# A change to a kernel

A Trainium2 kernel in raw Bass. Each change is traced through the code before it is run; then its result is given, and at the end why.

## The inputs

From the reference program:

~~~python
D_MODEL = 1024
BATCH = 1
SEQ = 1024
DEPTH = 1
GRID_W = 64
CTX_LEN = 256
HGRN_HEADS = 4
HGRN_KEY = 128
HGRN_VAL = 128
HGRN_KDIM = HGRN_HEADS * HGRN_KEY
HGRN_WIDTH = HGRN_HEADS * HGRN_VAL
CONV_WIDTH = D_MODEL - HGRN_WIDTH
CONV_KERNEL = 31
CONV_PAD = CONV_KERNEL // 2
CHUNK = 64
D_FF = (((8 * D_MODEL + 2) // 3 + 255) // 256) * 256
N_MOD = 6
EPS = 1e-6
F_MIN = 1e-30
PROJ_SIZES = (HGRN_KDIM, HGRN_KDIM, HGRN_KDIM, HGRN_WIDTH, HGRN_WIDTH, CONV_WIDTH, CONV_WIDTH)
D_IN = sum(PROJ_SIZES)
kernel_name = "hybrid_hgrn2_conformer_dit_block"
_drawn_inputs = setup_inputs
def setup_inputs(seed: int = 0) -> dict:
    key = jax.random.key(seed)
    ks = jax.random.split(key, 24)
    f32 = jnp.float32
    nrm = lambda k, shape, s: jax.random.normal(k, shape, f32) * s
    gain = lambda k, shape: 1.0 + 0.05 * jax.random.normal(k, shape, f32)
    return {
        "x": nrm(ks[0], (BATCH, SEQ, D_MODEL), 1.0),
        "c": nrm(ks[1], (BATCH, D_MODEL), 1.0),
        "ctx": nrm(ks[2], (BATCH, CTX_LEN, D_MODEL), 1.0),
        "c_ctx": nrm(ks[3], (D_MODEL,), 1.0),
        "w_mod": nrm(ks[4], (DEPTH, D_MODEL, N_MOD * D_MODEL), 0.5 * D_MODEL ** -0.5),
        "b_mod": nrm(ks[5], (DEPTH, N_MOD * D_MODEL), 0.02),
        "pre_mix_g": gain(ks[6], (DEPTH, D_MODEL)),
        "post_mix_g": gain(ks[7], (DEPTH, D_MODEL)),
        "pre_ffn_g": gain(ks[8], (DEPTH, D_MODEL)),
        "post_ffn_g": gain(ks[9], (DEPTH, D_MODEL)),
        "w_in": nrm(ks[10], (DEPTH, D_MODEL, D_IN), D_MODEL ** -0.5),
        "w_out": nrm(ks[11], (DEPTH, D_MODEL, D_MODEL), D_MODEL ** -0.5),
        "hgrn_lb_fwd": nrm(ks[12], (DEPTH, HGRN_KDIM), 1.0),
        "hgrn_lb_bwd": nrm(ks[13], (DEPTH, HGRN_KDIM), 1.0),
        "hgrn_onorm_g": gain(ks[14], (DEPTH, HGRN_VAL)),
        "conv_dw_w": nrm(ks[15], (DEPTH, CONV_KERNEL, CONV_WIDTH), CONV_KERNEL ** -0.5),
        "conv_dw_b": nrm(ks[16], (DEPTH, CONV_WIDTH), 0.02),
        "conv_ln_g": gain(ks[17], (DEPTH, CONV_WIDTH)),
        "conv_ln_b": nrm(ks[18], (DEPTH, CONV_WIDTH), 0.02),
        "ffn_w_gate": nrm(ks[19], (DEPTH, D_MODEL, D_FF), D_MODEL ** -0.5),
        "ffn_w_up": nrm(ks[20], (DEPTH, D_MODEL, D_FF), D_MODEL ** -0.5),
        "ffn_w_down": nrm(ks[21], (DEPTH, D_FF, D_MODEL), D_FF ** -0.5),
    }
def setup_inputs(seed=0):
    import zlib
    import numpy as np
    out = dict(_drawn_inputs(seed))
    spreads = {}
    factors = {'ctx': 8.0,
     'c_ctx': 8.0,
     'post_mix_g': 3.716,
     'pre_ffn_g': 2.999,
     'post_ffn_g': 3.787,
     'hgrn_onorm_g': 5.134,
     'conv_dw_b': 7.192,
     'conv_ln_g': 4.607,
     'conv_ln_b': 21.7}
    for name, (base, spread) in spreads.items():
        noise = np.random.default_rng([zlib.crc32(name.encode()), seed]).standard_normal(out[name].shape)
        drawn = base * np.exp(spread * noise) if base else spread * noise
        out[name] = __import__('jax').numpy.asarray(drawn.astype(out[name].dtype))
    for name, factor in factors.items():
        out[name] = (out[name] * factor).astype(out[name].dtype)
    return out
~~~

## The kernel

This version passes the check below. Parts that the changes do not touch are left out, as marked.

~~~python
from contextlib import ExitStack
import numpy as np
import concourse.bass as bass
from concourse import mybir
F32 = mybir.dt.float32
F32R = mybir.dt.float32r
U8 = mybir.dt.uint8
ALU = mybir.AluOpType
ACT = mybir.ActivationFunctionType
P = 128
DM = 1024
KT = DM // P
SEQ = 1024
CTX = 256
TOK = CTX + SEQ
XT, CT = SEQ // P, CTX // P
NT = XT + CT
HEADS = 4
GRID = 64
ROWS = SEQ // GRID
TAPS = 31
PAD = TAPS // 2
DFF = 2816
FT = DFF // P
EPS = 1e-6
F_MIN = 1e-30
BANK = 512
LEVELS = 7
TORD = list(range(CT, NT)) + list(range(CT))
GROUPS = [range(0, 4), range(4, 8), range(8, 10)]
XBANK = [0, 1, 2, 4, 6, 3, 5, 7] + [3 + r % 5 for r in range(16)]
R_C, R_CC, R_BM, R_PREM, R_PREF, R_POSTM, R_POSTF, R_LBF, R_LBB, R_DWB, R_LNG, R_LNB, R_ON = (
    0, 8, 16, 64, 72, 80, 88, 96, 100, 104, 108, 112, 116)
NVEC = 117
TILES = [("b", 3072), ("a", 2560), ("ff", 512), ("fb", 1024), ("q", 0), ("g", 2048), ("v", 1536)]
NTILE = len(TILES)
UNITS = [(p, kind, n) for p, (kind, _) in enumerate(TILES)
         for n in range(3 if kind in ("ff", "fb", "v") else 2)]
UNITS.insert(-1, (NTILE - 1, "vt", 0))
UNITS += [(NTILE - 1, "vt", 1), (NTILE - 1, "vt", 2)]
NUNIT = len(UNITS)
GRING = 3
GEMM_BY = ["dve" if k in ("g", "a") else "act" for _, k, _ in UNITS]
SCAN = 3
USES = [("level", l, hf) for l in range(LEVELS + 1) for hf in range(2)]
_scan = [[("turn", g, d) for d in range(2)] for g in range(SCAN)], [[("outer", g, d) for d in range(2)] for g in range(SCAN)]
USES += _scan[0][0]
for _g in range(SCAN):
    USES += _scan[1][_g]
    if _g + 1 < SCAN:
        USES += _scan[0][_g + 1]
USES += [("o", 0, 0), ("o", 1, 0), ("ssq", 0, 0), ("rb", 0, 0), ("rb", 1, 0)]
NUSE = len(USES)
LRING, LBASE = 5, 3
USE_BY = ["act" if u[0] in ("turn", "ssq") or u[:2] == ("level", 0) else "dve" for u in USES]
def ordinal(by, i):
    return by[:i].count(by[i])
def ring_wait(by, ring, i):
    n = len(by)
    j = i - ring if i >= ring else max(k for k in range(n) if k % ring == i % ring)
    return by[j], ordinal(by, j), 0 if i >= ring else 1
LEVEL_AT = [0, 1, 2, 3, 4, 5, 6, 7]
TURN_AT, OUTER_AT = 8, 9
OUT_AT = 12
PE_STEPS = [[] for _ in UNITS]
for _i, _u in enumerate(USES):
    _at = {"level": LEVEL_AT[_u[1] % 8], "turn": TURN_AT + _u[1], "outer": OUTER_AT + _u[1], "o": OUT_AT,
           "ssq": OUT_AT + 1, "rb": OUT_AT + 2}[_u[0]]
    PE_STEPS[_at].append(_i)
CHUNKS_FIRST = [3, 3, 2, 2, 2, 2, 2]
CHUNK_LATE = [(0, 1), (1, 0), (1, 1), (2, 1)]
NLATE = len(CHUNK_LATE)
TAPS_FIRST = [0, 0, 0, 0, 2, 2, 2, 2, 2, 2, 3, 3, 3, 3, 2, 2, 2, 0, 0, 0]
TAPS_AFTER = [0, 0, 0, 0, 1, 1, 1, 1, 3, 2, 4, 1, 6, 3, 3, 3, 0, 1, 0, 0]
assert sum(TAPS_FIRST) == sum(TAPS_AFTER) == TAPS - 1
assert sum(CHUNKS_FIRST) == 2 * KT and 2 * NLATE == KT
WO_ORDER = [0, 1, 2, 4, 5, 6, 7, 3]
CAT_ORDER = [(k, hf) for hf in range(2) for k in range(4, 8)]
EARLY = [0, 1, 2]
PARTS = [(t, n) for t in (4, 5, 0, 1, 2, 3, 6, 7) for n in range(2)]
PART_STEPS = {2: 3, 3: 2, 4: 1, 5: 1, 6: 2, 7: 4, 8: 3}
TAIL, TAIL_AT = [("sum", 0), ("sum", 1)], [0, 0]
NORM_AT = {4: ("var", 0), 5: ("rb", 0), 9: ("var", 1), 10: ("rb", 1)}
for _u in range(2, OUT_AT + 2):
    _n = sum(v for k, v in PART_STEPS.items() if k < _u)
    _at = [NORM_AT[_u]] if _u in NORM_AT else []
    _at += [("part",) + p for p in PARTS[_n:_n + PART_STEPS.get(_u, 0)]]
    _at += {OUT_AT: [("gate", 0), ("gate", 1)]}.get(_u, [])
    _at += {9: [("rest", 0, 0), ("rest", 0, 1)], 10: [("rest", 1, 0), ("rest", 1, 1)],
            11: [("rest", 2, 0)], OUT_AT + 1: [("rest", 2, 1)]}.get(_u, [])
    TAIL += _at
    TAIL_AT += [_u] * len(_at)
TAIL_BY = ["held" if u == ("sum", 1) else "dve" if u[0] in ("sum", "rb", "rest") else "act" for u in TAIL]
TAIL_BANK = [0, 2]
for _u in TAIL_AT[2:]:
    TAIL_BANK.append(1 - (len(TAIL_BANK) % 2) if _u < 8 else (len(TAIL_BANK) + 2) % 3)
LAST_EARLY = TAIL.index(("part",) + PARTS[-1])
def taps_after(after, u):
    return range(sum(after[:u]), sum(after[:u + 1]))
N_GACT, N_GDVE = GEMM_BY.count("act"), GEMM_BY.count("dve")
N_UACT, N_UDVE = USE_BY.count("act"), USE_BY.count("dve")
NK = LEVELS + 1
NSTATE = 2 * 3 * SCAN
BODY_STEPS = 41
NGROUP = FT // 2
def scan_chunk(d, n):
    if d == 0:
        return n
    return CT - 1 - n if n < CT else NT - 1 - (n - CT)
def last_unit(p):
    return max(u for u, (q, kind, _) in enumerate(UNITS) if q == p and kind != "vt")
def kernel_program(nc, x, ctx, w_mod, w_in, w_out, ffn_w_gate, ffn_w_up, ffn_w_down,
                   conv_dw_w, vectors, ident_in, masks_in, out):
    with ExitStack() as es:
        free = [(nc.sbuf_base + 31) // 32 * 32]
        spot = {}
        def sb(name, shape, dt=F32, offset=None):
            if offset is None:
                offset = free[0]
                free[0] += (int(np.prod(shape[1:])) * (1 if dt == U8 else 4) + 31) // 32 * 32
            spot[name] = offset
            return nc.alloc_sbuf_tensor_at(name, shape, dt, offset=offset)
        RAW = 3
        def align(to):
            free[0] = (free[0] + to - 1) // to * to
        def slots(name, places, dt=F32R):
            return [sb(f"{name}{'abcdef'[i]}", [P, 2, DM], dt, offset=o) for i, o in enumerate(places)]
        align(512)
        RAW0 = free[0]
        RING = [RAW0, RAW0 + 8192, RAW0 + 16384]
        ring = slots("ring", RING)
        ring_in = slots("ringin", RING, F32)
        free[0] = RAW0 + 28672
        ident = sb("ident", [P, P])
        masks = sb("masks", [P, LEVELS, P], U8)
        vec = sb("vec", [P, NVEC])
        taps = sb("taps", [P, 4, TAPS])
        mod = sb("mod", [P, 6, KT, 2])
        gain = sb("gain", [P, KT, 2])
        gain2 = sb("gain2", [P, KT])
        gate = sb("gate", [P, 2, KT])
        silc = sb("silc", [P, KT, 32])
        sel = sb("sel", [P, 2, 2])
        silt = sb("silt", [P, 2, KT])
        lb = sb("lb", [P, 3, 8])
        lbt = sb("lbt", [P, 3, 8])
        ones = sb("ones", [P, P])
        eps = sb("eps", [P, 1])
        ss = sb("ss", [P, 2, NT])
        rr = sb("rr", [P, 2, NT])
        hss = sb("hss", [P, 2, XT])
        lss = sb("lss", [P, 2, XT])
        align(512)
        hT = sb("hT", [P, 2, KT, TOK], F32R)
        A0 = spot["hT"]
        cat = sb("cat", [P, 8, SEQ])
        W0 = free[0]
        F = sb("F", [P, 2, TOK])
        K = sb("K", [P, 2, TOK])
        Q = sb("Q", [P, 2, SEQ])
        qraw = sb("qraw", [P, SEQ])
        T = sb("T", [P, 2, TOK // 2])
        V = sb("V", [P, NT, P])
        AT = sb("AT", [P, SEQ])
        S = sb("S", [P, 2, XT, P])
        KC = sb("KC", [P, SEQ], offset=spot["S"])
        KTok = sb("KTok", [P, 2, 3, P])
        free[0] += 1024
        conv_u = sb("conv_u", [P, SEQ])
        assert free[0] <= nc.sbuf_usable_end, (free[0], nc.sbuf_usable_end)
        xst = sb("xst", [P, NT, DM], offset=W0)
        xfull = sb("xfull", [P, 4, BANK], offset=W0 + 40960)
        vrow = sb("vrow", [P, P], offset=W0 + 49152)
        trow = sb("trow", [P, 4 * P], offset=W0 + 49152 + 512)
        junk = sb("junk", [P, DM], offset=W0 + 49152 + 2560)
        mask32 = sb("mask32", [P, LEVELS, P], offset=W0 + 49152 + 2560 + 4096)
        mraw = sb("mraw", [P, KT, DM], offset=spot["cat"])
        mrow = sb("mrow", [P, 2, BANK], offset=A0 + 32768)
        macc = sb("macc", [P, 2, DM], offset=spot["K"])
        vT = sb("vT", [P, 2, BANK], offset=RAW0 + RAW * 2 * DM * 4)
        diag = sb("diag", [P, 8, P], offset=RAW0 + RAW * 2 * DM * 4)
        arena = sb("arena", [P, 28 * DM], offset=A0)
        cat_hi_t = sb("cathi", [P, 8, DM], F32R, offset=A0)
        cat_lo_t = sb("catlo", [P, 8, DM], F32R, offset=spot["cat"])
        sig_t = sb("sigt", [P, 8, DM], offset=A0)
        WO_AT = {0: A0 + 32768, 1: A0 + 40960, 2: A0 + 49152, 3: A0 + 49152, 4: A0 + 57344, 5: A0 + 65536,
                 6: A0 + 73728, 7: RAW0 + 20480}
        wo_t = [sb(f"wo{k}", [P, 2, DM], F32R, offset=WO_AT[k]) for k in range(KT)]
        wo_in = [sb(f"woin{k}", [P, 2, DM], offset=WO_AT[k]) for k in range(KT)]
        PART_AT = [spot["conv_u"]] + [RAW0 + 4096 * i for i in range(5)] + [W0, W0 + 4096]
        part = [sb(f"part{t}", [P, DM], offset=PART_AT[t]) for t in range(XT)]
        mixt = sb("mixt", [P, DM], offset=W0 + 43008)
        x2t = sb("x2t", [P, KT, P], offset=W0 + 47104)
        Gb = sb("Gb", [P, DM], offset=W0 + 51200)
        junkm = sb("junkm", [P, DM], offset=W0 + 55296)
        row_acc = sb("rowacc", [P, DM], offset=W0 + 47104)
        row_raw = [sb(f"rowraw{i}", [P, DM], offset=o) for i, o in enumerate((W0 + 55296, spot["conv_u"]))]
        h2f = sb("h2f", [P, KT, P], offset=spot["conv_u"])
        h2Ta = sb("h2Ta", [P, 2, KT, BANK], F32R, offset=W0 + 10240)
        SLOTS = [A0 + 32768, A0 + 40960, RAW0, RAW0 + 8192, RAW0 + 16384, W0]
        slot = [sb(f"slot{i}", [P, 2, DM], F32R, offset=o) for i, o in enumerate(SLOTS)]
        slot_raw = [sb(f"slotraw{i}", [P, 2, DM], offset=o) for i, o in enumerate(SLOTS)]
        mid = sb("mid", [P, 2, 2, 2, SEQ], F32R, offset=A0 + 49152)
        mid32 = sb("mid32", [P, 2, BANK], offset=W0 + 43008)
        sgm = sb("sgm", [P, 2, BANK], offset=RAW0 + 24576)
        xres = sb("xres", [P, XT, DM], offset=W0 + 10240)
        junk2 = sb("junk2", [P, DM], offset=RAW0)
        yg = sb("yg", [P, 2, DM], offset=RAW0 + 8192)
        def h2T(hf, q, k):
            if hf == 0:
                return h2Ta[:, q, k, :]
            return (cat_hi_t if q == 0 else cat_lo_t)[:, k, 0:BANK]
        def h2_block(t, q):
            sl = slice((t % 4) * P, (t % 4 + 1) * P)
            return h2Ta[:, q, :, sl] if t < 4 else (cat_hi_t if q == 0 else cat_lo_t)[:, :, sl]
        def y_half(t, hf):
            return view(arena, t * DM + BANK + hf * 20 * DM, [(1, BANK)])
        def y_row(t):
            return view(arena, t * DM + BANK, [(20 * DM, 2), (1, BANK)])
        def halves(a):
            return a.rearrange("p (h n) -> p h n", h=2)
        def last(n):
            return isinstance(n, int) and n == NGROUP - 1
        def down_slot(n, j):
            return j if last(n) else 4 + j
        def gu_at(n, pos):
            if isinstance(n, int) and n == 0:
                return pos % 2, pos // 2, [0, 4, 2, 0][pos]
            return pos // 2, pos % 2, 2 * (pos % 2)
        bank = [es.enter_context(nc.psum_tensor(f"bank{i}", [P, BANK], F32)) for i in range(8)]
        x1_dram = nc.dram_tensor("x1_scratch", [SEQ, DM], F32, kind="Internal").ap()
        def sem(name):
            return es.enter_context(nc.semaphore(name))
        small_in = sem("small_in")
        x_in = [sem(f"x_in{i}") for i in range(NT)]
        mod_in = [sem(f"mod_in{i}") for i in range(KT)]
        raw_in = [sem(f"raw_in{i}") for i in range(RAW)]
        x1_in = [sem(f"x1_in{i}") for i in range(3)]
        x1_store = [sem(f"x1_store{i}") for i in range(3)]
        res_in = [sem(f"res_in{i}") for i in range(XT)]
        slot_in = [sem(f"slot_in{i}") for i in range(6)]
        wo_sem = [sem(f"wo_in{i}") for i in range(KT)]
        out_done = [sem(f"out_done{i}") for i in range(XT)]
        pe_cols, cols_done, sil_sig, lb_exp = sem("pe_cols"), sem("cols_done"), sem("sil_sig"), sem("lb_exp")
        mod_full, mod_row, mod_turned, mod_done = (sem("mod_full"), sem("mod_row"), sem("mod_turned"),
                                                   sem("mod_done"))
        chunk_in, mod_used = [sem(f"chunk_in{i}") for i in range(6)], sem("mod_used")
        x_root, xn_ready, xp_full = sem("x_root"), sem("xn_ready"), sem("xp_full")
        x_hi, x_full = sem("x_hi"), sem("x_full")
        lo_dve, lo_pool, late_in = sem("lo_dve"), sem("lo_pool"), sem("late_in")
        row_in, gate_ready = [sem(f"row_in{i}") for i in range(2)], sem("gate_ready")
        w_hi, w_lo = sem("w_hi"), sem("w_lo")
        gemm_full, gemm_act, gemm_dve, g_sig = sem("gemm_full"), sem("gemm_act"), sem("gemm_dve"), sem("g_sig")
        use_full, use_act, use_dve = sem("use_full"), sem("use_act"), sem("use_dve")
        k_ready, kc_ready, q_ready, k_sum = sem("k_ready"), sem("kc_ready"), sem("q_ready"), sem("k_sum")
        state_done, sq_ready, rs_ready, conv_done = sem("state_done"), sem("sq_ready"), sem("rs_ready"), sem("conv_done")
        tail_full, tail_act, tail_dve = sem("tail_full"), sem("tail_act"), sem("tail_dve")
        ln_centred, ln_square, ln_sum = sem("ln_centred"), sem("ln_square"), sem("ln_sum")
        ln_root, ln_rstd, ln_normed, ln_sig, ln_out = (sem("ln_root"), sem("ln_rstd"), sem("ln_normed"),
                                                       sem("ln_sig"), sem("ln_out"))
        cat_hi, cat_lo, o_hi, o_lo = sem("cat_hi"), sem("cat_lo"), sem("o_hi"), sem("o_lo")
        last_hi, last_lo, mix_sum = sem("last_hi"), sem("last_lo"), sem("mix_sum")
        g_full, g_done = sem("g_full"), sem("g_done")
        mix_full, mix_root, mix_done, x1_root = sem("mix_full"), sem("mix_root"), sem("mix_done"), sem("x1_root")
        h2_used = sem("h2_used")
        x2_ready, h2_full, h2_free, h2_hi, h2_lo = (sem("x2_ready"), sem("h2_full"), sem("h2_free"),
                                                    sem("h2_hi"), sem("h2_lo"))
        f_hi, f_lo, split_free = sem("f_hi"), sem("f_lo"), sem("split_free")
        gu_full, gu_sig, gu_free, mid_hi, mid_lo = (sem("gu_full"), sem("gu_sig"), sem("gu_free"),
                                                    sem("mid_hi"), sem("mid_lo"))
        down_full, down_free, gu_part = sem("down_full"), sem("down_free"), sem("gu_part")
        y_root, y_gated, y_done = sem("y_root"), sem("y_gated"), sem("y_done")
        dve_step, act_step = sem("dve_step"), sem("act_step")
        class Steps:
            def __init__(self, eng, s):
                self.eng, self.s, self.base, self.n = eng, s, 0, 0
            def __call__(self, ins):
                self.n += 1
                ins.then_inc(self.s, 1)
                return self.n
            def wait(self, n=None):
                self.eng.wait_ge(self.s, self.base + (self.n if n is None else n))
        def view(t, offset, dims):
            a = t[:]
            return bass.AP(a.tensor, a.offset + offset, [list(a.ap[0])] + [list(d) for d in dims])
        def first(s):
            return isinstance(s, int) and s == 0
        def cat_tile(i):
            return cat[:, bass.ds(i, 1), :].rearrange("p o n -> p (o n)")
        def tap_views(h, n):
            k = n + (n >= PAD)
            t0, t1 = max(0, PAD - k), GRID - max(0, k - PAD)
            out = cat_tile(h + 4).rearrange("p (r c) -> p r c", c=GRID)[:, :, t0:t1]
            src = conv_u[:].rearrange("p (r c) -> p r c", c=GRID)[:, :, t0 + k - PAD:t1 + k - PAD]
            return out, src, tap_weight(h, k)
        def tap_weight(h, k):
            return (taps[:, h, k:k + 1] if isinstance(h, int) else
                    taps[:, bass.ds(h, 1), k:k + 1].rearrange("p o n -> p (o n)"))
        xf = x.rearrange("b (t p) d -> (b t) p d", p=P)
        cf = ctx.rearrange("b (t p) d -> (b t) p d", p=P)
        outf = out.rearrange("b (t p) d -> (b t) p d", p=P)
        wm = w_mod.rearrange("l (k p) (m n) -> (l m) k p n", p=P, m=6)
        win = w_in.rearrange("l (k p) n -> (l p) k n", p=P)
        wo = w_out.rearrange("l (k p) n -> (l k) p n", p=P)
        wg = ffn_w_gate.rearrange("l (k p) n -> (l p) k n", p=P)
        wu = ffn_w_up.rearrange("l (k p) n -> (l p) k n", p=P)
        wd = ffn_w_down.rearrange("l (k p) n -> (l k) p n", p=P)
        MODS = [1, 0, 2, 3, 4, 5]
        CHUNK_AT = [1, 2, 5, 6, 7]
        NCH = len(CHUNK_AT)
        SLOT = [0, 1, 2, 0, 1, 2, 1]
        SLOT_TILES = [[p for p in range(NTILE) if SLOT[p] == r] for r in range(RAW)]
        def head_fill(s, p):
            mine = SLOT_TILES[SLOT[p]]
            return s * len(mine) + (mine.index(p) + 1)
        def ffn_rounds(eng, body):
            body(0, 0)
            body(1, 1)
            with eng.Fori(0, (NGROUP - 3) // 2) as r:
                body(r * 2 + 2, 0)
                body(r * 2 + 3, 1)
            body(NGROUP - 1, (NGROUP - 1) % 2)
        def gu_no(n, j):
            return j if first(n) else n * 6 + (j - 2)
        def down_no(n, j):
            if last(n):
                return 6 * NGROUP - 2 + j
            return n * 6 + (8 + j)
        def x_part(i):
            g, k = i // KT, i % KT
            t0, n = TORD[GROUPS[g][0]] * P, len(GROUPS[g]) * P
            a = 1 if g == 2 else 0
            return (slice(t0, t0 + n), bank[XBANK[i]][:, 0:n], xfull[:, i % 4, 0:n],
                    gain[:, k, a:a + 1], mod[:, 0, k, a:a + 1])
        block = es.enter_context(nc.Block())
        @block.sync
        def _(sp):
            sp.dma_start(vrow[0:NVEC, :], vectors).then_inc(small_in, 16)
            sp.dma_start(trow[0:TAPS, :], conv_dw_w.rearrange("l t n -> (l t) n")).then_inc(small_in, 16)
            sp.dma_start(ident[:], ident_in).then_inc(small_in, 16)
            sp.dma_start(mask32[:], masks_in).then_inc(small_in, 16)
            def load_x(t):
                n = TORD[t]
                sp.dma_start(xst[:, t, :], cf[n] if n < CT else xf[n - CT]).then_inc(x_in[t], 16)
            def load_mod(n):
                for k in range(KT):
                    if n:
                        sp.wait_ge(mod_full, (n - 1) * KT + k + 1)
                    sp.dma_start(mraw[:, k, :], wm[MODS[n], k]).then_inc(mod_in[k], 16)
            def load_chunk(c):
                if c < NCH:
                    sp.wait_ge(mod_full, 2 * KT)
                else:
                    sp.wait_ge(mod_used, c - NCH + 2)
                sp.dma_start(mraw[:, CHUNK_AT[c % NCH], :], wm[MODS[2 + c // KT], c % KT]).then_inc(chunk_in[c % NCH], 16)
            def load_tile(s, p):
                col = (s - 1) * P + (P + TILES[p][1])
                mine = SLOT_TILES[SLOT[p]]
                k = mine.index(p)
                if k:
                    sp.wait_ge(gemm_full, s * NUNIT + (last_unit(mine[k - 1]) + 1))
                elif not first(s):
                    sp.wait_ge(gemm_full, s * NUNIT + (last_unit(mine[-1]) + 1 - NUNIT))
                sp.dma_start(ring_in[SLOT[p]][:, 1, :].rearrange("p (k n) -> p k n", k=KT),
                             win[:, :, bass.ds(col, P)]).then_inc(raw_in[SLOT[p]], 16)
            def load_late(s, k):
                sp.wait_ge(mod_used, s * NLATE + (2 * KT + 1 - NLATE + k))
                sp.dma_start(mraw[:, 7, :].rearrange("p (o n) -> p o n", o=1),
                             wm[4, bass.ds(sp.snap(s * NLATE + (k - NLATE)), 1)].rearrange("o p n -> p o n")
                             ).then_inc(late_in, 16)
            def load_row(k):
                if k < 2:
                    sp.wait_ge(h2_lo if k else x1_root, XT)
                else:
                    sp.wait_ge(mod_used, 3 * KT + k)
                sp.dma_start(row_raw[k % 2][:], wm[5, k]).then_inc(row_in[k % 2], 16)
            load_mod(0)
            for t in range(4):
                load_x(t)
            load_tile(0, 0)
            load_mod(1)
            load_tile(0, 1)
            for t in range(4, NT):
                load_x(t)
            load_tile(0, 2)
            for c in range(2 * KT):
                if c in (11, 15):
                    load_tile(0, c // 4 + 1)
                load_chunk(c)
            load_tile(0, 5)
            load_tile(1, 0)
            load_tile(0, 6)
            with sp.Fori(1, HEADS - 1) as s:
                load_tile(s, 1)
                load_tile(s, 2)
                for k in range(2):
                    load_late(s, k)
                load_tile(s, 3)
                for k in range(2, NLATE):
                    load_late(s, k)
                for p in range(4, NTILE):
                    load_tile(s, p)
                load_tile(s + 1, 0)
            for p in range(1, NTILE):
                load_tile(HEADS - 1, p)
            sp.wait_ge(gemm_full, HEADS * NUNIT)
            for k in WO_ORDER[:-1]:
                sp.dma_start(wo_in[k][:, 1, :], wo[k]).then_inc(wo_sem[k], 16)
            def load_ffn(i, n, kind):
                row = n * 2 + int(kind[1])
                at = row if kind[0] == "d" else row * P
                at = at if isinstance(at, int) else sp.snap(at)
                if kind[0] == "d":
                    sp.dma_start(slot_raw[i][:, 1, :].rearrange("p (o n) -> p o n", o=1),
                                 wd[bass.ds(at, 1)].rearrange("o p n -> p o n")).then_inc(slot_in[i], 16)
                else:
                    w = wg if kind[0] == "g" else wu
                    sp.dma_start(slot_raw[i][:, 1, :].rearrange("p (k n) -> p k n", k=KT),
                                 w[:, :, bass.ds(at, P)]).then_inc(slot_in[i], 16)
            GU = ["g0", "u0", "g1", "u1"]
            sp.wait_ge(tail_full, LAST_EARLY + 1)
            sp.dma_start(wo_in[3][:, 1, :], wo[3]).then_inc(wo_sem[3], 16)
            for j in range(2):
                load_ffn(j, 0, GU[j])
            for t in range(XT + 2):
                if t < XT:
                    if t >= 3:
                        sp.wait_ge(x1_store[t % 3], 16 * (t // 3))
                        sp.wait_ge(x2_ready, t - 2)
                    sp.dma_start(y_row(t % 3), halves(xf[t])).then_inc(x1_in[t % 3], 16)
                if t >= 2:
                    sp.wait_ge(mix_done, t - 1)
                    sp.dma_start(halves(x1_dram[(t - 2) * P:(t - 1) * P, :]),
                                 y_row((t - 2) % 3)).then_inc(x1_store[(t - 2) % 3], 16)
                if t == 4:
                    load_ffn(2, 0, GU[2])
                if t == 5:
                    sp.wait_ge(mix_done, 5)
                    load_ffn(3, 0, GU[3])
            sp.wait_ge(mix_full, 2 * XT)
            for j in range(2):
                load_ffn(4 + j, 0, f"d{j}")
            def round_loads(n, par):
                if isinstance(n, int) and n == 1:
                    for k in range(KT):
                        load_row(k)
                if not last(n):
                    for j in range(4):
                        sp.wait_ge(gu_full, n * 8 + (j + 5 if first(n) else 4 * (j // 2) + 3 + j % 2))
                        load_ffn(j, n + 1, GU[j])
                else:
                    sp.wait_ge(gu_full, n * 8 + 4)
                    for j in range(2):
                        load_ffn(j, n, f"d{j}")
                if not first(n) and not last(n):
                    sp.wait_ge(down_full, n * 16)
                    for j in range(2):
                        load_ffn(4 + j, n, f"d{j}")
            ffn_rounds(sp, round_loads)
            for t in range(3):
                sp.wait_ge(x1_store[t], 16 * len(range(t, XT, 3)))
            sp.wait_ge(gu_full, 8 * NGROUP)
            for t in range(XT):
                sp.dma_start(xres[:, t, :], x1_dram[t * P:(t + 1) * P, :]).then_inc(res_in[t], 16)
            for t in range(XT - 1):
                sp.wait_ge(y_done, t + 1)
                sp.dma_start(outf[t], xres[:, t, :]).then_inc(out_done[t], 16)
            for hf in range(2):
                sl = slice(hf * BANK, (hf + 1) * BANK)
                sp.wait_ge(y_done, XT + hf)
                sp.dma_start(outf[XT - 1][:, sl], xres[:, XT - 1, sl]).then_inc(out_done[XT - 1], 16)
            for t in range(XT - 1):
                sp.wait_ge(out_done[t], 16)
            sp.wait_ge(out_done[XT - 1], 32)
        @block.tensor
        def _(pe):
            def mm(o, l, r, start, stop):
                return pe.matmul(o, l, r, start=start, stop=stop, skip_group_check=True)
            def product(o, a, b, start, stop):
                mm(o, a[0], b[0], start, False)
                mm(o, a[0], b[1], False, False)
                return mm(o, a[1], b[0], False, stop)
            pe.wait_ge(small_in, 16 * 4)
            pe.transpose(bank[0][:, 0:NVEC], vrow[0:NVEC, :], ident[0:NVEC, 0:NVEC]).then_inc(pe_cols, 1)
            for j in range(4):
                ins = pe.transpose(bank[1][:, j * TAPS:(j + 1) * TAPS], trow[0:TAPS, j * P:(j + 1) * P],
                                   ident[0:TAPS, 0:TAPS])
            ins.then_inc(pe_cols, 1)
            def mod_step(n, k):
                b0, bt = LBASE + 2 * n, 7
                if k < KT:
                    pe.wait_ge(mod_in[k], 16 * (n + 1))
                    for q in range(2):
                        g = 32 * (2 * (k % 2) + q)
                        ins = mm(bank[b0][g:g + 32, :], silc[:, k, :], mraw[:, k, q * BANK:(q + 1) * BANK],
                                 k < 2, k >= KT - 2)
                    ins.then_inc(mod_full, 1)
                else:
                    pe.wait_ge(mod_row, n + 1)
                    if n:
                        pe.wait_ge(mod_done, n)
                    for j in range(KT):
                        c0 = n * 2 * KT + 2 * j
                        ins = mm(bank[bt][:, c0:c0 + 2], mrow[:, n % 2, (j % 4) * P:(j % 4 + 1) * P], sel[:, j // 4, :], True, True)
                    ins.then_inc(mod_turned, 1)
            def mod_sum(n, src, out):
                pe.wait_ge(mod_used, (n - 1) * KT + 1)
                for j in range(KT):
                    ins = mm(out[:, j:j + 1], src[:, j * P:(j + 1) * P], ones[:, 0:1], True, True)
                ins.then_inc(mod_turned, 1)
            def turn_x(i):
                g, k = i // KT, i % KT
                if k == 0:
                    pe.wait_ge(xn_ready, GROUPS[g][-1] + 1)
                if i == 5:
                    pe.wait_ge(mod_done, 2)
                earlier = [j for j in range(i) if XBANK[j] == XBANK[i]]
                if earlier:
                    pe.wait_ge(x_hi, earlier[-1] + 1)
                    pe.wait_ge(x_full, earlier[-1] + 1)
                for c, t in enumerate(GROUPS[g]):
                    ins = mm(bank[XBANK[i]][:, c * P:(c + 1) * P], xst[:, t, k * P:(k + 1) * P], diag[:, t % 8, :],
                             True, True)
                ins.then_inc(xp_full, 1)
            pe.wait_ge(cols_done, 2)
            for k in range(KT + 1):
                mod_step(0, k)
            for k in range(KT + 1):
                mod_step(1, k)
                if k == 3:
                    for i in range(5):
                        turn_x(i)
            def wait_bank(by, ring, i, s, act_sem, dve_sem):
                who, k, ago = ring_wait(by, ring, i)
                n = by.count(who)
                pe.wait_ge(act_sem if who == "act" else dve_sem, s * n + ((1 - ago) * n + k + 1))
            def project(s, u):
                p, kind, n = UNITS[u]
                b = bank[u % GRING]
                if n == 0 and kind != "vt":
                    pe.wait_ge(w_lo, s * NTILE + (p + 1))
                wait_bank(GEMM_BY, GRING, u, s, gemm_act, gemm_dve)
                def w(k):
                    return [ring[SLOT[p]][:, q, k * P:(k + 1) * P] for q in range(2)]
                if kind == "vt":
                    v = UNITS.index((p, "v", n))
                    pe.wait_ge(gemm_act, s * N_GACT + (N_GACT + ordinal(GEMM_BY, v) + 1))
                    for t in range(min(4, NT - 4 * n)):
                        ins = pe.transpose(b[:, t * P:(t + 1) * P], vT[:, n % 2, t * P:(t + 1) * P], ident[:])
                else:
                    t0 = n * BANK if kind in ("ff", "fb", "v") else CTX + n * BANK
                    wd_ = min(BANK, TOK - t0)
                    for k in range(KT):
                        if first(s) and u in (0, 1, 4):
                            i = (u + 1) // 2 * KT + k
                            pe.wait_ge(lo_pool if i % 2 else lo_dve, i // 2 + 1)
                        ins = product(b[:, 0:wd_], w(k), [hT[:, q, k, t0:t0 + wd_] for q in range(2)],
                                      k == 0, k == KT - 1)
                ins.then_inc(gemm_full, 1)
            def use(h, i):
                kind, a1, a2 = USES[i]
                b = bank[LBASE + i % LRING]
                wait_bank(USE_BY, LRING, i, h, use_act, use_dve)
                if isinstance(h, int) and h == HEADS - 2 and i == LRING - 1:
                    pe.wait_ge(mod_done, 5)
                if kind == "level":
                    l, hf = a1, a2
                    if hf == 0 and l == 0:
                        pe.wait_ge(k_sum, h + 1)
                    elif hf == 0:
                        pe.wait_ge(kc_ready, h * LEVELS + l)
                        pe.wait_ge(q_ready, h * NK + l)
                    for cc in range(4):
                        ch = hf * 4 + cc
                        o = b[:, cc * P:(cc + 1) * P]
                        if l == 0:
                            ins = mm(o, AT[:, ch * P:(ch + 1) * P], qraw[:, ch * P:(ch + 1) * P], True, True)
                        else:
                            bs = 1 << (l - 1)
                            q = view(Q, ch * P, [(2 * bs, P // (2 * bs)), (SEQ + bs, 2), (1, bs)])
                            ins = mm(o, KC[:, ch * P:(ch + 1) * P], q, True, True)
                elif kind == "turn":
                    if a1 == 0 and a2 == 0:
                        pe.wait_ge(k_ready, h * NK + NK)
                    for j in range(3):
                        ch = scan_chunk(a2, 3 * a1 + j)
                        ins = pe.transpose(b[:, j * P:(j + 1) * P], K[:, a2, ch * P:(ch + 1) * P], ident[:])
                elif kind == "outer":
                    if a2 == 0:
                        if a1 == 0:
                            pe.wait_ge(gemm_act, h * N_GACT + 2 * N_GACT)
                        pe.wait_ge(use_act, h * N_UACT + (N_UACT + 2 + 2 * a1 + 2))
                    for j in range(3):
                        ch = scan_chunk(a2, 3 * a1 + j)
                        ins = mm(b[:, j * P:(j + 1) * P], KTok[:, a2, j, :], V[:, ch, :], True, True)
                elif kind == "o":
                    if a1 == 0:
                        pe.wait_ge(state_done, h * NSTATE + NSTATE)
                        pe.wait_ge(q_ready, h * NK + NK)
                        pe.wait_ge(use_dve, h * N_UDVE + (N_UDVE + 2 * LEVELS))
                    for cc in range(4):
                        ch = a1 * 4 + cc
# ... lines 603 to 627 left out
            def pe_step(s):
                for u in range(NUNIT):
                    project(s, u)
                    for i in PE_STEPS[u]:
                        use(s - 1, i)
                    if u == 0 and isinstance(s, int):
                        wait_bank(USE_BY, LRING, LRING - 1, s - 1, use_act, use_dve)
                        mod_sum(4, cat[:, 3], bank[LBASE + LRING - 1])
# ... lines 636 to 675 left out
            def mix_step(b, t, n, k, start, stop):
                return product(b[:], [c[:, k, t * P:(t + 1) * P] for c in (cat_hi_t, cat_lo_t)],
                               [wo_t[k][:, q, n * BANK:(n + 1) * BANK] for q in range(2)], start, stop)
# ... lines 679 to 684 left out
            def gate_rows():
                pe.wait_ge(gate_ready, 1)
                for j in range(KT):
                    ins = mm(bank[6 + j // 4][:, (j % 4) * P:(j % 4 + 1) * P], view(gate, KT + j, [(0, P)]),
                             ident[:], True, True)
                ins.then_inc(g_full, 1)
# ... lines 691 to 708 left out
            def turn2(t):
                pe.wait_ge(x2_ready, t + 1)
                for half in range(2):
                    if t >= 1:
                        pe.wait_ge(h2_used if half else h2_free, t)
                    for k in range(4):
                        ins = pe.transpose(bank[6 + half][:, k * P:(k + 1) * P], x2t[:, half * 4 + k, :], ident[:])
                    ins.then_inc(h2_full, 1)
# ... lines 717 to 748 left out
                def part(i, n, fi, start, stop):
                    t, hf = i // 2, i % 2
                    return product(bank[(4 + i) % 8][:], [mid[:, n % 2, fi, q, t * P:(t + 1) * P] for q in range(2)],
                                   [slot[down_slot(n, fi)][:, q, hf * BANK:(hf + 1) * BANK] for q in range(2)],
                                   start, stop)
# ... lines 754 to 789 left out
        def _(act):
# ... lines 791 to 797 left out
            def x_rms(t):
                act.wait_ge(x_in[t], 16)
                if step.n:
                    step.wait()
                step(act.activation(junk[:], xst[:, t, :], ACT.Square, accum_out=ss[:, 0, t:t + 1]))
                step.wait()
                act.activation(ss[:, 1, t:t + 1], ss[:, 0, t:t + 1], ACT.Sqrt, bias=eps[:], scale=1.0 / DM).then_inc(x_root, 1)
            def mod_rows(n):
                act.wait_ge(mod_full, KT * (n + 1))
                act.activation(mrow[:, n % 2, :], bank[LBASE + 2 * n][:], ACT.Copy).then_inc(mod_row, 1)
            act.sem_inc(gemm_act, N_GACT)
            act.sem_inc(use_act, N_UACT)
            def head_hi(s, p):
                act.wait_ge(raw_in[SLOT[p]], head_fill(s, p) * 16)
                act.activation(ring[SLOT[p]][:, 0], ring_in[SLOT[p]][:, 1], ACT.Copy).then_inc(w_hi, 1)
            def part_hi(i):
                sl, src, _, scale, shift = x_part(i)
                act.wait_ge(mod_done, 2)
                act.wait_ge(xp_full, i + 1)
                act.activation(hT[:, 0, i % KT, sl], src, ACT.Identity, scale=scale, bias=shift).then_inc(x_hi, 1)
# ... lines 818 to 862 left out
            def level_keys(h, l):
                bs = 1 << (l - 1)
                act.wait_ge(k_ready, h * NK + l)
                if l > 1:
                    act.wait_ge(use_full, h * NUSE + 2 * l)
                act.activation(view(KC, 0, [(2 * bs, SEQ // (2 * bs)), (bs, 2), (1, bs)]),
                               view(K, CTX, [(2 * bs, SEQ // (2 * bs)), (TOK + bs, 2), (1, bs)]),
                               ACT.Copy).then_inc(kc_ready, 1)
# ... lines 871 to 888 left out
            def act_body(s, gemm, rec, more):
                for u in range(NUNIT):
                    p, _, n = UNITS[u]
                    if u == 0 and not first(s):
                        head_hi(s, 1)
                    if u == last_unit(NTILE - 2):
                        head_hi(s, NTILE - 1)
                    evac(s, u)
                    if u == last_unit(NTILE - 2) + 2 and more:
                        head_hi(s + 1, 0)
                    if n == 0 and 1 <= p < NTILE - 1 and p != NTILE - 2:
                        head_hi(s, p + 1)
                    if rec:
# ... lines 902 to 911 left out
            def wo_hi(i):
                k = WO_ORDER[i]
                act.wait_ge(wo_sem[k], 16)
                act.activation(wo_t[k][:, 0], wo_in[k][:, 1], ACT.Copy).then_inc(o_hi, 1)
            def cat_parts(k, hf=None):
                sl = slice(0, SEQ) if hf is None else slice(hf * BANK, (hf + 1) * BANK)
                act.activation(cat_hi_t[:, k, sl], cat[:, k, sl], ACT.Copy).then_inc(cat_hi if k != 3 else last_hi, 1)
            def squares(hf):
                for j in range(4):
                    sl = slice(hf * BANK, (hf + 1) * BANK)
                    act.wait_ge(ln_centred, 4 * hf + j + 1)
                    act.activation(sig_t[:, 4 + j, sl], cat[:, 4 + j, sl], ACT.Square).then_inc(ln_square, 1)
            def ln_roots(hf):
                i = TAIL.index(("var", hf))
                cols = slice(4 * hf, 4 * hf + 4)
                act.wait_ge(tail_full, i + 1)
                act.activation(lss[:, 0, cols], bank[TAIL_BANK[i]][:, cols], ACT.Sqrt, bias=eps[:],
                               scale=1.0 / BANK).then_inc(tail_act, 1)
            def swish_sig(hf, js=range(4)):
                for j in js:
                    sl = slice(hf * BANK, (hf + 1) * BANK)
                    g, b = vec[:, R_LNG + j:R_LNG + j + 1], vec[:, R_LNB + j:R_LNB + j + 1]
                    act.wait_ge(ln_normed, 4 * hf + j + 1)
                    act.activation(sig_t[:, 4 + j, sl], cat[:, 4 + j, sl], ACT.Sigmoid, scale=g, bias=b)
                    act.activation(cat[:, 4 + j, sl], cat[:, 4 + j, sl], ACT.Identity, scale=g, bias=b).then_inc(ln_sig, 1)
            def ln_parts(hf):
                for j in range(4):
                    act.wait_ge(ln_out, 4 * hf + j + 1)
                    cat_parts(4 + j, hf)
            def tail_take(i):
                u = TAIL[i]
                act.wait_ge(tail_full, i + 1)
                if u[0] == "gate":
                    out = Gb[:, u[1] * BANK:(u[1] + 1) * BANK]
                else:
                    out = part[u[1]][:, u[2] * BANK:(u[2] + 1) * BANK]
                act.activation(out, bank[TAIL_BANK[i]][:], ACT.Copy).then_inc(tail_act, 1)
            def takes(*kinds):
                for i, u in enumerate(TAIL):
                    if u in kinds:
                        tail_take(i)
            def rec_act(u):
                for i in PE_STEPS[u]:
                    act_use(HEADS - 1, i)
                if u in LEVEL_AT[:-1]:
                    level_keys(HEADS - 1, LEVEL_AT.index(u) + 1)
# ... lines 958 to 962 left out
            def parts_of(u, a=0, b=None):
                n = sum(v for k, v in PART_STEPS.items() if k < u)
                for p in PARTS[n:n + PART_STEPS[u]][a:b]:
                    tail_take(TAIL.index(("part",) + p))
# ... lines 967 to 1013 left out
            def mix_root_(t):
                act.wait_ge(mix_sum, 2 * t + 2)
                step(act.activation(junkm[:], part[t][:], ACT.Square, accum_out=ss[:, 1, t:t + 1]))
                step.wait()
                act.activation(rr[:, 1, t:t + 1], ss[:, 1, t:t + 1], ACT.Sqrt, bias=eps[:],
                               scale=1.0 / DM).then_inc(mix_root, 1)
            def x1_root_(t):
                act.wait_ge(mix_done, t + 1)
                step(act.activation(halves(junkm[:]), y_row(t % 3), ACT.Square, accum_out=ss[:, 0, t:t + 1]))
                step.wait()
                act.activation(rr[:, 0, t:t + 1], ss[:, 0, t:t + 1], ACT.Sqrt, bias=eps[:],
                               scale=1.0 / DM).then_inc(x1_root, 1)
# ... lines 1026 to 1036 left out
            def gu_hi(n, j):
                act.wait_ge(slot_in[j], n * 16 + 16)
                act.activation(slot[j][:, 0], slot_raw[j][:, 1], ACT.Copy).then_inc(f_hi, 1)
            def down_hi(n, j):
                i = down_slot(n, j)
                act.wait_ge(slot_in[i], n * 16 + (32 if last(n) else 16))
                act.activation(slot[i][:, 0], slot_raw[i][:, 1], ACT.Copy).then_inc(f_hi, 1)
# ... lines 1044 to 1108 left out
        def _(pool):
            def lo_part(lo, full, hi):
                return pool.tensor_tensor(lo, full, hi.bitcast(F32), ALU.subtract)
            def head_lo(s, p):
                pool.wait_ge(w_hi, s * NTILE + (p + 1))
                lo_part(ring[SLOT[p]][:, 1], ring_in[SLOT[p]][:, 1], ring[SLOT[p]][:, 0]).then_inc(w_lo, 1)
            for g in range(3):
                if g < 2:
                    head_lo(0, g)
                for i in range(g * KT + 1, (g + 1) * KT, 2):
                    sl, _, full, _, _ = x_part(i)
                    pool.wait_ge(x_full, i + 1)
                    lo_part(hT[:, 1, i % KT, sl], full, hT[:, 0, i % KT, sl]).then_inc(lo_pool, 1)
            for p in range(2, NTILE):
                head_lo(0, p)
            with pool.Fori(1, HEADS) as s:
                for p in range(NTILE):
                    head_lo(s, p)
            def wo_lo(i):
                k = WO_ORDER[i]
                pool.wait_ge(o_hi, i + 1)
                lo_part(wo_t[k][:, 1], wo_in[k][:, 1], wo_t[k][:, 0]).then_inc(o_lo, 1)
            def cat_low(i):
                k, hf = (i, None) if i < len(EARLY) else CAT_ORDER[i - len(EARLY)]
                sl = slice(0, SEQ) if hf is None else slice(hf * BANK, (hf + 1) * BANK)
                pool.wait_ge(cat_hi, i + 1)
                lo_part(cat_lo_t[:, k, sl], cat[:, k, sl], cat_hi_t[:, k, sl]).then_inc(cat_lo, 1)
# ... lines 1136 to 1140 left out
            def ffn_lo(no, i):
                pool.wait_ge(f_hi, no + 1)
                lo_part(slot[i][:, 1], slot_raw[i][:, 1], slot[i][:, 0]).then_inc(f_lo, 1)
# ... lines 1144 to 1148 left out
            def pool_round(n, par):
                if not first(n):
                    for j in range(2):
                        ffn_lo(down_no(n - 1, j), 4 + j)
                if not last(n):
                    for j in range(4):
                        ffn_lo(gu_no(n + 1, j), j)
# ... lines 1156 to 1159 left out
        def _(dve):
# ... lines 1161 to 1188 left out
            def norm_x(t):
                dve.wait_ge(x_root, t + 1)
                step(dve.reciprocal(rr[:, 0, t:t + 1], ss[:, 1, t:t + 1]))
                step.wait()
                if t >= 8:
                    dve.wait_ge(xp_full, KT)
                dve.tensor_scalar(diag[:, t % 8, :], ident[:], rr[:, 0, t:t + 1], None, ALU.mult).then_inc(xn_ready, 1)
# ... lines 1196 to 1217 left out
            def late_chunk(s, k):
                dve.wait_ge(late_in, s * (16 * NLATE) + 16 * (k + 1 - NLATE))
                dve.wait_ge(mod_used, s * NLATE + (2 * KT + 1 - NLATE + k))
                w = silc[:, bass.ds(s * NLATE + (k - NLATE), 1), 0:1].rearrange("p o n -> p (o n)")
                dve.scalar_tensor_tensor(cat[:, 3], mraw[:, 7, :], w, cat[:, 3], ALU.mult, ALU.add).then_inc(mod_used, 1)
            def row_chunk(k):
# ... lines 1224 to 1241 left out
            def part_full(i):
                _, src, full, scale, shift = x_part(i)
                dve.wait_ge(x_hi, i + 1)
                if i >= 4 and i % 2:
                    dve.wait_ge(lo_pool, (i - 4) // 2 + 1)
                elif i >= 4:
                    dve.wait_ge(lo_dve, (i - 4) // 2 + 1)
                dve.tensor_scalar(full, src, scale, shift, ALU.mult, ALU.add).then_inc(x_full, 1)
            def part_lo(i):
                sl, _, full, _, _ = x_part(i)
                dve.wait_ge(x_full, i + 1)
                dve.tensor_tensor(hT[:, 1, i % KT, sl], full, hT[:, 0, i % KT, sl].bitcast(F32),
                                  ALU.subtract).then_inc(lo_dve, 1)
# ... lines 1255 to 1282 left out
            def conv_start(h):
                dve.wait_ge(gemm_dve, h * N_GDVE + N_GDVE + 2)
                c = cat_tile(h + 4)
                bias = vec[:, bass.ds(h + R_DWB, 1)]
                conv_last[0] = step(dve.tensor_scalar(c, conv_u[:], tap_weight(h, PAD), bias, ALU.mult, ALU.add))
            def conv_tap(h, n):
                out, src, w = tap_views(h, n)
                step.wait(conv_last[0])
                conv_last[0] = step(dve.scalar_tensor_tensor(out, src, w, out, ALU.mult, ALU.add))
            def conv_end():
                step.wait(conv_last[0])
                dve.sem_inc(conv_done, 1)
# ... lines 1295 to 1407 left out
            def dve_body(s, rec, taps, more):
                for u in range(NUNIT):
                    take(s, u)
                    if rec:
                        rec_step(s - 1, u, 0)
                        if more and (u, 0) in CHUNK_LATE:
                            late_chunk(s, CHUNK_LATE.index((u, 0)))
                    if UNITS[u][1:] == ("a", 1):
                        conv_start(s)
                    for n in taps_after(taps, u):
                        conv_tap(s, n)
                    if rec:
                        rec_step(s - 1, u, 1)
                        if u == 1 and not more:
                            mod_take(4, bank[LBASE + LRING - 1])
                        if more and (u, 1) in CHUNK_LATE:
                            late_chunk(s, CHUNK_LATE.index((u, 1)))
                    else:
                        for c in taps_after(CHUNKS_FIRST, u):
# ... lines 1427 to 1449 left out
            def sum_squares(hf):
                sl = slice(hf * BANK, (hf + 1) * BANK)
                dve.wait_ge(ln_square, 4 * hf + 4)
                step(dve.tensor_tensor(sig_t[:, 4:6, sl], sig_t[:, 4:6, sl], sig_t[:, 6:8, sl], ALU.add))
                step.wait()
                dve.tensor_tensor(sig_t[:, 4, sl], sig_t[:, 4, sl], sig_t[:, 5, sl], ALU.add).then_inc(ln_sum, 1)
            def rstds(hf):
                cols = slice(4 * hf, 4 * hf + 4)
                dve.wait_ge(tail_act, ordinal(TAIL_BY, TAIL.index(("var", hf))) + 1)
                dve.reciprocal(lss[:, 1, cols], lss[:, 0, cols]).then_inc(ln_rstd, 1)
# ... lines 1460 to 1467 left out
            def swish(hf):
                for j in range(4):
                    sl = slice(hf * BANK, (hf + 1) * BANK)
                    dve.wait_ge(ln_sig, 4 * hf + j + 1)
                    dve.tensor_tensor(cat[:, 4 + j, sl], cat[:, 4 + j, sl], sig_t[:, 4 + j, sl], ALU.mult).then_inc(ln_out, 1)
            def early_cat(k):
                dve.wait_ge(cat_hi, k + 1)
                dve.tensor_tensor(cat_lo_t[:, k], cat[:, k], cat_hi_t[:, k].bitcast(F32), ALU.subtract).then_inc(cat_lo, 1)
            def early_wo(i):
                k = WO_ORDER[i]
                dve.wait_ge(o_hi, i + 1)
                dve.tensor_tensor(wo_t[k][:, 1], wo_in[k][:, 1], wo_t[k][:, 0].bitcast(F32), ALU.subtract).then_inc(o_lo, 1)
            def first_half_lo():
                for i in range(len(EARLY), len(EARLY) + 4):
                    k, hf = CAT_ORDER[i - len(EARLY)]
                    sl = slice(hf * BANK, (hf + 1) * BANK)
                    dve.wait_ge(cat_hi, i + 1)
                    dve.tensor_tensor(cat_lo_t[:, k, sl], cat[:, k, sl], cat_hi_t[:, k, sl].bitcast(F32),
                                      ALU.subtract).then_inc(cat_lo, 1)
            def rest(t, n):
                i = TAIL.index(("rest", t, n))
                out = part[t][:, n * BANK:(n + 1) * BANK]
                dve.wait_ge(tail_full, i + 1)
                dve.wait_ge(tail_act, ordinal(TAIL_BY, TAIL.index(("part", t, n))) + 1)
                dve.tensor_tensor(out, bank[TAIL_BANK[i]][:], out, ALU.add).then_inc(tail_dve, 1)
# ... lines 1493 to 1547 left out
            def x1(t):
                dve.wait_ge(mix_root, t + 1)
                step(dve.reciprocal(rr[:, 1, t:t + 1], rr[:, 1, t:t + 1]))
                step.wait()
                dve.wait_ge(x1_in[t % 3], 16 * (t // 3 + 1))
                dve.scalar_tensor_tensor(y_row(t % 3), halves(mixt[:]), rr[:, 1, t:t + 1], y_row(t % 3),
                                         ALU.mult, ALU.add).then_inc(mix_done, 1)
# ... lines 1555 to 1659 left out
MATRICES = ["x", "ctx", "w_mod", "w_in", "w_out", "ffn_w_gate", "ffn_w_up", "ffn_w_down", "conv_dw_w"]
VECTORS = ["c", "c_ctx", "b_mod", "pre_mix_g", "pre_ffn_g", "post_mix_g", "post_ffn_g", "hgrn_lb_fwd",
           "hgrn_lb_bwd", "conv_dw_b", "conv_ln_g", "conv_ln_b", "hgrn_onorm_g"]
def shape_constants():
    i = np.arange(P)
    xor = i[:, None] ^ i[None, :]
    masks = np.stack([(xor >= 1 << l) & (xor < 2 << l) for l in range(LEVELS)], 1).astype(np.float32)
    return {"ident": np.eye(P, dtype=np.float32), "masks": masks}
def lay_out(inputs):
    arrays = {f"in_{n}": np.ascontiguousarray(inputs[n]) for n in MATRICES}
    arrays["vectors"] = np.concatenate([np.reshape(inputs[n], (-1, P)) for n in VECTORS])
    arrays.update(shape_constants())
    return arrays
def kernel(**inputs):
# ... lines 1674 to 1677 left out
    args = [nc.dram_tensor(n, list(a.shape), mybir.dt.from_np(a.dtype), kind="ExternalInput").ap()
            for n, a in arrays.items()]
    args.append(nc.dram_tensor("out", [1, SEQ, DM], F32, kind="ExternalOutput").ap())
# ... lines 1681 to 1683 left out
~~~

## The check

Each version is built for the chip and then run in the instruction-level simulator with its race detector on. The run must end, and the outputs must be finite and agree with the reference within bounds. A version can fail by a data race, a semaphore race, a deadlock, NaN or inf, wrong values, a read of memory that it has not written, or a refusal by the build. The simulator fills memory that was never written with NaN and refuses most reads of bytes that still belong to an earlier tile.

## Change 1, to the kernel above

~~~diff
--- before.py
+++ after.py
@@ -68,7 +68,7 @@
            "ssq": OUT_AT + 1, "rb": OUT_AT + 2}[_u[0]]
     PE_STEPS[_at].append(_i)
 CHUNKS_FIRST = [3, 3, 2, 2, 2, 2, 2]
-CHUNK_LATE = [(0, 1), (1, 0), (1, 1), (2, 1)]
+CHUNK_LATE = [(2, 1), (3, 1), (13, 1), (18, 1)]
 NLATE = len(CHUNK_LATE)
 TAPS_FIRST = [0, 0, 0, 0, 2, 2, 2, 2, 2, 2, 3, 3, 3, 3, 2, 2, 2, 0, 0, 0]
 TAPS_AFTER = [0, 0, 0, 0, 1, 1, 1, 1, 3, 2, 4, 1, 6, 3, 3, 3, 0, 1, 0, 0]
@@ -393,13 +393,14 @@
             with sp.Fori(1, HEADS - 1) as s:
                 load_tile(s, 1)
                 load_tile(s, 2)
-                for k in range(2):
-                    load_late(s, k)
+                load_late(s, 0)
                 load_tile(s, 3)
-                for k in range(2, NLATE):
-                    load_late(s, k)
-                for p in range(4, NTILE):
-                    load_tile(s, p)
+                load_late(s, 1)
+                load_late(s, 2)
+                load_tile(s, 4)
+                load_tile(s, 5)
+                load_late(s, 3)
+                load_tile(s, 6)
                 load_tile(s + 1, 0)
             for p in range(1, NTILE):
                 load_tile(HEADS - 1, p)
~~~

### Trace

1. Hunks.
 - Hunk 1: `CHUNK_LATE` changes from (0,1),(1,0),(1,1),(2,1) to (2,1),(3,1),(13,1),(18,1). It fixes after which unit `dve_body` calls `late_chunk`, which reads `mraw[:, 7, :]` and `silc`, updates `cat[:, 3]` and increments `mod_used`.
 - Hunk 2: in the `sp.Fori(1, HEADS - 1)` body, the order becomes tiles 1, 2, late 0, tile 3, late 1, late 2, tiles 4, 5, late 3, tile 6, tile (s+1, 0). It touches `late_in`, `mod_used`, `raw_in`, `mraw[:, 7, :]` and the ring slots.

2. Do the unit numbers exist, and is every chunk used once? `UNITS` by hand: b is 0,1; a is 2,3; ff is 4-6; fb is 7-9; q is 10,11; g is 12,13; v0 is 14, v1 is 15, vt0 is 16 (inserted before the last element), v2 is 17, vt1 is 18, vt2 is 19. So `NUNIT` is 20, and 2, 3, 13 and 18 are all valid. `NLATE` stays 4 and `2 * NLATE == KT` holds. All four have second member 1, and `if more and (u, 1) in CHUNK_LATE` serves them. Counts close.

3. Buffer reuse of `mraw[:, 7, :]`. `load_late(s, k)` waits `mod_used >= s * 4 + 13 + k`. At s=1 the values are 17, 18, 19, 20; at s=2 they are 21 to 24. `load_chunk` waits `c - NCH + 2`, so chunk c raises `mod_used` to c+2. The 16 early chunks therefore leave 17. Late 0 starts after all of them, and each later one starts after the previous `late_chunk` has completed its read. Since `late_chunk` waits `late_in` at 16(k+1) for s=1, and only one late load is in flight at a time, the full 16 means all data landed, as the Trainium skill's DMA page says of completion semaphores. `mod_sum(4, ...)` waits `3 * KT + 1` = 25 = 17 + 8, unchanged. No race here.

4. Could `cat[:, 3]` be taken for something else at the later units? The late updates run for s=1 and s=2, whose recurrences are for heads 0 and 1, and `cat_tile(h + 4)` for convolution is 5 and 6. Successive updates are ordered by the `mod_used` wait in `late_chunk`. The `rec_out` lines are left out, so its writes are not guessed at. Nothing printed conflicts.

5. Can the new SP order stall? SP takes its waits in order, so a tile behind a `load_late` is issued only after that wait passes. At s=1:
 - Late 0 waits 17, already reachable from head 0. Tile 3 follows, waiting for `gemm_full` of unit 1.
 - Late 1 waits 18, met by DVE at the end of unit 2. Late 2 waits 19, met at the end of DVE unit 3.
 - Tile 4 is behind late 2. ScalarE asks for it through `if n == 0 and 1 <= p < NTILE - 1 and p != NTILE - 2: head_hi(s, p + 1)` at p=3, u=7. DVE unit 3 needs tile 1 (loaded earlier), and ScalarE by then has asked for tile 2 at u=2, issued before late 0. Tile 3's `head_hi` comes at u=4 and its load sits behind late 0 alone. No cycle.
 - Tile 5 is asked for at p=4, u=10. Its slot 2 waits for unit 6. No cycle.

6. Tile 6 is now behind late 3, which waits `mod_used >= 20`. That value is reached only by `late_chunk(1, 2)`, at (13, 1): after `take(1, 13)`, `rec_step(0, 13, 0)`, the taps of unit 13 and `rec_step(0, 13, 1)` in the DVE program. Who needs tile 6, and when? In `act_body`:
 `if u == last_unit(NTILE - 2): head_hi(s, NTILE - 1)` and then `evac(s, u)`.
 `last_unit(5)` is 13. So at u=13, before `evac(s, 13)` and before ScalarE's recurrence work of unit 13, ScalarE executes `act.wait_ge(raw_in[SLOT[p]], head_fill(s, p) * 16)` with p=6: slot 1, tiles [1, 4, 6], fill 1*3+3 = 6, value 96. Only the tile 6 load brings the sixth fill.

7. Does DVE need ScalarE's unit 13 before it reaches the late chunk? ScalarE's queue is in order, so `evac(1, 13)` and the `ssq` use cannot run while `head_hi(1, 6)` waits. Two links are candidates.
 - Unit 13 is ("g", 1). `GEMM_BY` makes DVE release the g bank, and a semaphore `g_sig` exists beside `gemm_act` and `gemm_dve`. A gate multiplied by its sigmoid needs ScalarE's sigmoid before DVE's product. The bodies of `evac` and `take` are left out, so this link rests on the names.
 - `PE_STEPS[13]` holds `ssq`, whose `USE_BY` is "act", and `rb` is at PE step 14, with `rs_ready` between them. The DVE reciprocal for it would fall in `rec_step(0, 13, ·)`, whose body is also left out.
 With either link the cycle is: ScalarE waits for `raw_in[1]` of 96; SP holds tile 6 behind late 3, which waits for `mod_used` of 20; DVE waits at unit 13 for ScalarE's work of unit 13. This does not depend on timing.

8. Did the earlier order avoid this? There late 3 waited for chunk 2, at (1, 1), so DVE passed it long before unit 13. Tile 6 then waited only for `gemm_full` of unit 11. The move to (13, 1) makes the dependence.

9. Late 3's use at (18, 1) and late 0 of s=2 at 21 come after tiles (2,0) to (2,2) in SP's order, so the passage between heads has no further cycle.

10. Weighing: buffer reuse, counts and slot order close. What remains is the cycle at s=1, u=13 among SP, ScalarE and DVE. The ScalarE and SP sides are printed; the DVE side rests on left-out lines, but two separate links point to it. The forecast is a hang in the first loop trip.

Verdict before the run: it deadlocks (chance of passing: 12 in 100).

### Result

The version deadlocked.

~~~text
DeadlockException: Deadlock detected!
simulate(): machine quiescent with 7 timeline(s) still parked — deadlock:
  Core 0: ACT waits for SP, SP waits for DVE, DVE waits for ACT.
  The program has branches, so an instruction said to be still to come may never run.
  Core 0: ACT is stuck at I-5681 (Activation, kernel.py:813): raw_in1 (Sem120) is 80 and must be >= 96. SP I-257 (DMACopy, kernel.py:364) adds 16 on each pass of its loop, and SP is stuck in that loop at I-9192; 5 more instructions would add to it.
  Core 0: SP is stuck at I-9192 (FusedRegOps, just before kernel.py:368): mod_used (Sem172) is 19 and must be >= 20. DVE I-7086 (TensorScalarPtr, kernel.py:1223) adds 1 on each pass of its loop, and DVE is stuck in that loop at I-9297; 11 more instructions would add to it.
  Core 0: DVE is stuck at I-9297 (FusedRegOps, just before kernel.py:1278): g_sig (Sem189) is 3 and must be >= 4. ACT I-5669 (Activation, kernel.py:852) adds 1 on each pass of its loop, and ACT is stuck in that loop at I-5681; 3 more instructions would add to it.
  Core 0: PE is stuck at I-2004 (RegisterAlu, just before kernel.py:479): w_lo (Sem185) is 13 and must be >= 14. PL I-6485 (TensorTensor, kernel.py:1112) adds 1 on each pass of its loop, and PL is stuck in that loop at I-6509; 6 more instructions would add to it.
  Core 0: PL is stuck at I-6509 (TensorTensor, kernel.py:1112): w_hi (Sem184) is 13 and must be >= 14. ACT I-5480 (Activation, kernel.py:813) adds 1 on each pass of its loop, and ACT is stuck in that loop at I-5681; 12 more instructions would add to it.
~~~

## Trying a fix

Steps 6 and 7 found this cycle. ACT's `raw_in1` at 80 of 96 is tile 6; SP's `mod_used` at 19 of 20 is `load_late(1, 3)`; DVE's `g_sig` at 3 of 4 is step 7's first link. Tile 6 must be issued before that late load.

~~~diff
--- before.py
+++ after.py
@@ -400,6 +400,6 @@
                 load_tile(s, 4)
                 load_tile(s, 5)
+                load_tile(s, 6)
                 load_late(s, 3)
-                load_tile(s, 6)
                 load_tile(s + 1, 0)
             for p in range(1, NTILE):
~~~

Tile 6 now waits only for `gemm_full` of unit 11, so ScalarE can pass unit 13 and DVE can reach the late chunk that raises `mod_used` to 20. Tile (s+1, 0) stays behind late 3, but ScalarE asks for it only after `evac(s, 15)`. No count or buffer wait changes. Late 0 of head 2 needs 21, given at unit 18 of head 1, with tiles 1 and 2 already issued. The left-out `rec_step` lines are the remaining risk. Chance of passing: 90 in 100.

The patched version passed the check.

The run confirms that the swap ends the cycle and that nothing behind it fails; the patched version was not run on a chip. It cures the fault and keeps all four late positions. Tile 6 adds no wait that late 3 would otherwise meet later: the `gemm_full` wait for unit 11 is met before DVE passes unit 13. "Tile 6 now waits only" holds for its own wait: it still follows late 1 and late 2. Late 3 could also follow `load_tile(s + 1, 0)`.

## Why change 1 failed

The rule comes from the code: each engine meets its waits in program order, so a load must not stand behind a wait whose producer needs that load. Before the change, tile 6 stood behind late 3 too, but late 3 waited for the chunk at (1, 1), which needs nothing from tile 6. A chip would hang too (not run); the Trainium skill's page on debugging hangs lists unsatisfiable semaphore waits as a cause.

The trace in hindsight. The forecast of a hang was right, by the real cycle. Steps 6 and 7 decided it.

Step 9 is false in "Late 3's use at (18,1) and late 0 of s=2 at 21 come after tiles (2,0) to (2,2) in SP's order": the use is a DVE instruction, and nothing printed places it after those loads; in SP's order only late 0 of s=2 follows them. Its conclusion, that the passage between heads has no further cycle, held in the patched version.

Step 7 rested on left-out bodies for DVE's side. The result settles its first link, `g_sig`; the `ssq` link was not reached in the failing run and stays open.

To carry over. When a load is moved behind another on one issuing queue, or the step that meets the earlier load's wait is moved later, take the value that the earlier load waits for, find the consumer step that produces it, and check that this step does not need the load behind that wait, including through another engine's in-order queue.
